# A change to a kernel

A Trainium2 kernel in raw Bass. Each change is traced through the code before it is run; then its result is given, and at the end why.

## The inputs

From the reference program:

~~~python
D_MODEL = 1024
BATCH = 1
SEQ = 1024
DEPTH = 1
ML_H = 4
ML_HD = D_MODEL // 8
ML_W = ML_H * ML_HD
ML_CONV = 4
ML_CHUNK = 64
ATT_H = 8
ATT_KV = 2
ATT_HD = 64
ATT_W = ATT_H * ATT_HD
WINDOW = 128
ATT_BLOCK = WINDOW
ROPE_THETA = 10000.0
MIX_W = ML_W + ATT_W
IN_COLS = 4 * ML_W + 2 * ML_H + ATT_W + 2 * ATT_KV * ATT_HD
D_FF = 2816
FFN_CONV = 3
N_MOD = 6
RMS_EPS = 1e-6
HEAD_DIM = 64
N_Q_HEADS = 8
N_KV_HEADS = 2
Q_PER_KV = N_Q_HEADS // N_KV_HEADS
ATTN_WIDTH = N_Q_HEADS * HEAD_DIM
KV_WIDTH = N_KV_HEADS * HEAD_DIM
ROPE_PAIRS = HEAD_DIM // 4
Q_BLOCK = 128
POOL_WINDOWS = (2, 4, 8, 16)
N_POOL_GROUPS = len(POOL_WINDOWS)
POOL_WIDTH = D_MODEL - ATTN_WIDTH
POOL_GROUP_DIM = POOL_WIDTH // N_POOL_GROUPS
MIX_WIDTH = ATTN_WIDTH + POOL_WIDTH
IN_WIDTH = ATTN_WIDTH + 2 * KV_WIDTH + POOL_WIDTH
D_FF_2 = ((8 * D_MODEL // 3 + 255) // 256) * 256
GRID_W = 64
EPS = 1e-6
_drawn_inputs = setup_inputs
def setup_inputs(seed=0):
    out = dict(first_inputs(seed))
    for name, value in second_inputs(seed + 1).items():
        if name != "x":
            out[name + "_2"] = value
    return out
def setup_inputs(seed=0):
    import zlib
    import numpy as np
    out = dict(_drawn_inputs(seed))
    spreads = {}
    factors = {'pre_mix_g': 3.751,
     'ml_conv_b': 8.0,
     'ml_i_b': 200.0,
     'ml_norm_g': 7.46,
     'attn_sinks': 8.0,
     'attn_norm_g': 4.042,
     'post_mix_g': 3.787,
     'pre_ffn_g': 2.773,
     'ffn_conv_b': 6.994,
     'post_ffn_g': 3.962,
     'norm1_g_2': 2.774,
     'q_norm_g_2': 8.0,
     'k_norm_g_2': 8.0,
     'pool_b_2': 6.442,
     'pool_scale_2': 3.127,
     'norm2_g_2': 7.709}
    for name, (base, spread) in spreads.items():
        noise = np.random.default_rng([zlib.crc32(name.encode()), seed]).standard_normal(out[name].shape)
        drawn = base * np.exp(spread * noise) if base else spread * noise
        out[name] = __import__('jax').numpy.asarray(drawn.astype(out[name].dtype))
    for name, factor in factors.items():
        out[name] = (out[name] * factor).astype(out[name].dtype)
    return out
~~~

## The kernel

This version passes the check below. Parts that the changes do not touch are left out, as marked.

~~~python
import math
from contextlib import ExitStack
import concourse.bass as bass
from concourse import mybir
F32 = mybir.dt.float32
F32R = mybir.dt.float32r
ALU = mybir.AluOpType
ACT = mybir.ActivationFunctionType
AX = mybir.AxisListType
P = 128
D = 1024
T = 1024
DK = D // P
NB = T // P
HALF = 512
# ... lines 16 to 19 left out
GATE_COL = 4 * ML_W
# ... lines 21 to 23 left out
RING = 4
RAW = 2
AHEAD = 2
# ... lines 27 to 48 left out
    def __init__(self, off, i=None, per=0):
        self.off, self.i, self.per = off, i, per
# ... lines 51 to 54 left out
    def half(self, mul=1, add=0):
        return At(self.off // 2, self.i, self.per // 2).val(mul, add)
# ... lines 57 to 67 left out
    def __init__(self, eng, sem, start):
        self.eng, self.sem, self.n, self.box = eng, sem, start[0], start
    def step(self, ins):
        ins.then_inc(self.sem, 1)
        self.n += 1
        self.box[0] = self.n
    def wait(self, back=0):
        if self.n - back > 0:
            self.eng.wait_ge(self.sem, self.n - back)
    def link(self, ins):
        self.step(ins)
        self.wait()
def block_kernel(nc, a, out):
    ctx = ExitStack()
    with ctx:
# ... lines 83 to 85 left out
        def sem(name):
            if name not in sems:
                sems[name] = cleared.pop() if cleared else ctx.enter_context(nc.semaphore(name))
            return sems[name]
# ... lines 90 to 97 left out
        par = sb("par", [P, 384])
        mod = sb("mod", [P, 48])
        coef = sb("coef", [P, 48])
        identF = sb("identF", [P, P])
        onesF = sb("onesF", [P, P])
# ... lines 103 to 105 left out
        small = sb("small", [P, 64])
        identR = sb("identR", [P, P], F32R)
# ... lines 108 to 113 left out
        with nc.sbuf_tensor("row_hi", [P, RING * D], F32) as row_hi:
            pass
        whi = sb("whi", [P, RING, D], F32R)
        with nc.sbuf_tensor("row_lo", [P, RING * D], F32) as row_lo:
            pass
        wlo = sb("wlo", [P, RING, D], F32R)
        with nc.sbuf_tensor("chunk_work", [P, DK * T], F32) as chunk_work:
            pass
        hhi = sb("hhi", [P, DK, T], F32R)
        with nc.sbuf_tensor("lead_work", [P, DK * T], F32) as lead_work:
            pass
        hlo = sb("hlo", [P, DK, T], F32R)
        cbuf = sb("cbuf", [P, 4, T])
# ... lines 127 to 144 left out
        ps = [ctx.enter_context(nc.psum_tensor(f"ps{i}", [P, T], F32)) for i in range(4)]
        up, down = ps[0:2], ps[2:4]
        quad = [up[0], up[1], down[0], down[1]]
        x_park = nc.dram_tensor("x_park", (P, DK, T), F32, kind="Internal").ap()
# ... lines 149 to 151 left out
        hi_done, lo_done = sem("weights_hi"), sem("weights_lo")
        used = sem("tiles_multiplied")
        up_free = sem("up_free")
        s_dve, s_pool = sem("dve_step"), sem("pool_step")
        dve_n, pool_n = [0], [0]
# ... lines 157 to 190 left out
        def split_lo(dve, w):
            dve.wait_ge(hi_done, w.val(add=1 + RAW))
            hi, lo, src = whi[:, w.off % RING, :], wlo[:, w.off % RING, :], raw[:, w.off % RAW, :]
            if head_kind(w):
                for b in range(2):
                    hi_b, lo_b, src_b = head_parts(hi, lo, src, head_kind(w), b)
                    ins = nc.vector.tensor_tensor(lo_b, src_b, hi_b.bitcast(F32), ALU.subtract)
# ... lines 198 to 225 left out
        def tile_source(w):
            o = w.off
            if o < T_OUT:
                r = o - T_IN
                shift = 20 if r < 2 else 14 if r < 6 else -6 if r < 14 else -2 if r < 18 else -10
# ... lines 231 to 241 left out
        def product(pe, acc, w):
            s = w.off % RING
            pe.wait_ge(lo_done, w.val(add=1 + RAW))
            for hf in range(2):
                tok = slice(hf * HALF, (hf + 1) * HALF)
                for k in range(DK):
                    ws = slice(k * P, (k + 1) * P)
# ... lines 249 to 253 left out
        def half(h):
            return slice(h * HALF, (h + 1) * HALF)
        def product_by_tiles(pe, acc, w, between, passed=None):
            s = w.off % RING
            pe.wait_ge(lo_done, w.val(add=1 + RAW))
            for k in range(DK):
                if k in between:
                    between[k]()
                ws = slice(k * P, (k + 1) * P)
# ... lines 263 to 271 left out
        def product_half(acc, w, h, ks=range(DK)):
            s, tok = w % RING, half(h)
            for k in ks:
                ws = slice(k * P, (k + 1) * P)
# ... lines 276 to 279 left out
        def par_col(name, j=0, n=1):
            return par[:, PAR[name] + j:PAR[name] + j + n]
        def sum_squares(acc, sq, first, last):
            for hf in range(2):
                tok = slice(hf * HALF, (hf + 1) * HALF)
                mm = nc.tensor.matmul(acc[:, tok], onesF[:, :], sq[:, tok], start=first, stop=last)
            return mm
        def reduce_ada(bank, at, acc):
            for j in range(DK):
# ... lines 289 to 320 stand in the diff
        qg_scaled = coef[:, 36:37]
        gbias, eps, sinks_in, csig = small[:, 18:19], small[:, 19:20], small[:, 24:32], small[:, 32:40]
        s_par, s_small, s_c = sem("params_loaded"), sem("small_loaded"), sem("c_loaded")
        s_x = [sem(f"x_loaded{i}") for i in range(2)]
        s_ada = [sem(f"ada_loaded{i}") for i in range(len(ada_slots))]
# ... lines 326 to 336 stand in the diff
            if k == 0:
                return nc.vector.tensor_scalar(acc, row, csil[:, 0:1], None, ALU.mult)
            return nc.vector.scalar_tensor_tensor(out=acc, in0=row, scalar=csil[:, k:k + 1], in1=acc,
                                                  op0=ALU.mult, op1=ALU.add)
        def modulate(seg, sums):
            return nc.vector.tensor_tensor(mod[:, seg * DK:(seg + 1) * DK], sums, par[:, seg * DK:(seg + 1) * DK], ALU.add)
        def gains(c, gain, seg):
            return nc.vector.scalar_tensor_tensor(out=coef[:, 8 * c:8 * c + 8], in0=mod[:, 8 * seg:8 * seg + 8],
                                                  scalar=1.0 if seg in (1, 4) else 0.0, in1=par_col(gain, 0, 8),
                                                  op0=ALU.add, op1=ALU.mult)
# ... lines 347 to 437 stand in the diff
                ch = Chain(pool, s_pool, pool_n)
                for m in (par_in, identF, onesF, pairF, pairQ, causal, selF, band):
                    ch.step(nc.gpsimd.memset(m[tuple([slice(None)] * len(m.shape))], 1.0 if m is onesF else 0.0))
                ch.step(nc.gpsimd.memset(eps, EPS))
                ch.wait()
# ... lines 443 to 450 left out
                for b in range(4):
                    rows_ = pairQ[32 * b:32 * b + 32, :].rearrange("p (s h x) -> p s h x", s=2, h=2)
                    ch.link(nc.gpsimd.memset(rows_[:, :, b % 2, :], 1.0))
                for b in range(2):
                    select(band[:, b, :], [[-1, 2 * P]], P, 1, fill=NEG, op=ALU.is_ge)
# ... lines 456 to 523 stand in the diff
                srcs = {"ffn_conv_w01": a["ffn_conv_w"][0, 0:2, :].rearrange("t (j p) -> (t j) p", p=P),
                        "ffn_conv_w2": a["ffn_conv_w"][0, 2:3, :].rearrange("t (j p) -> (t j) p", p=P),
# ... lines 526 to 528 left out
                for name, k in PAR_ROWS:
                    if not name.startswith("pad"):
                        src = srcs[name] if name in srcs else a[name].rearrange("a (j p) -> (a j) p", p=P)
                        act.dma_start(par_in[r % P:r % P + k, r // P, :], src).then_inc(s_par, 16)
# ... lines 533 to 584 stand in the diff
                self.scaled_y, self.keep, self.back_parts = scaled_y, keep, back_parts
                self.shifted = sem(name + "_shifted") if keep is not None and shift is not None else None
                self.src, self.gain, self.shift, self.full = src, gain, shift, full
                self.y, self.y_gain, self.x_in, self.x_back = y, y_gain, x_in, x_back
                self.rounds = 2 if y is not None else 1
                self.squared = [sem(f"{name}_squares{r}") for r in range(self.rounds)]
                self.added = [sem(f"{name}_squares_added{r}") for r in range(self.rounds)]
                self.summed = [sem(f"{name}_sums{r}") for r in range(self.rounds)]
                self.rstd_done = [sem(f"{name}_rstd{r}") for r in range(self.rounds)]
                self.log_done, self.logs = sem(name + "_logs"), 0
                self.scaled, self.op_hi, self.op_lo = (sem(name + x) for x in ("_scaled", "_hi", "_lo"))
                self.parked = sem(name + "_x_parked")
                if self.rounds == 2:
                    self.y_scaled, self.x_sum = (sem(name + x) for x in ("_y_scaled", "_added"))
            def operand(self, k, tok):
                return cbuf[:, k % 2, tok] if self.keep is None else self.keep[:, k, tok]
            def sums(self, r, h):
                return up[r][:, half(h)]
            def slot(self, r, k):
# ... lines 604 to 606 left out
            def count(self, r, k, h, first):
                full = self.full if r == 0 else 0
                last = DK if first == 0 else self.n_total(r)
# ... lines 610 to 639 left out
            def pe_sums(self, pe, r, h):
                first = self.n_total(r)
# ... lines 642 to 674 left out
            def dve_operands(self, dve, h, ks):
                tok, n0 = half(h), h * DK
                for k in ks:
# ... lines 678 to 685 left out
                    if k >= 1:
                        j = k - 1
                        dve.wait_ge(self.op_hi, n0 + j + 1)
                        if self.shift is None or self.shifted:
                            ins = nc.vector.tensor_tensor(hlo[:, j, tok], self.operand(j, tok),
                                                          hhi[:, j, tok].bitcast(F32), ALU.subtract)
                        else:
                            ins = nc.vector.scalar_tensor_tensor(
# ... lines 694 to 797 left out
        def exponents(dve, c):
            dve.wait_ge(rows_in[c // 2], 16)
            nc.vector.tensor_tensor(row_bc[:, :, tok(c)], row_bc[:, :, tok(c)],
                                    causal[:, :].unsqueeze(1).to_broadcast([P, ML_H, P]), ALU.add).then_inc(masked, 1)
# ... lines 802 to 809 left out
        def stage_heads(sp):
# ... lines 811 to 814 left out
            for h in range(2):
                src = [a[n][0].rearrange("(a b j) -> b a j", a=2, b=2) for n in ("q_norm_g_2", "k_norm_g_2")]
                dst = (head_gains[0].rearrange("(b h a j) -> h b a j", b=2, h=2, a=2)[h],
                       head_gains[1].rearrange("(h b a j) -> h b a j", b=2, h=2, a=2)[h])
# ... lines 819 to 827 stand in the diff
                    if n == 0:
# ... lines 829 to 839 left out
                if t == N_IN - 1:
                    sp.wait_ge(rows_stored, 16)
                    sp.wait_ge(late_reduced, 6 - ADA_FIRST)
# ... lines 843 to 846 left out
                    sp.wait_ge(gains_stored, 16)
# ... lines 848 to 854 stand in the diff
                for k in range(DK):
# ... lines 856 to 859 left out
            for t in range(2, N_IN):
                pe.wait_ge(up_free, t + 1)
# ... lines 862 to 878 left out
        def in_act(act):
            def rotate(r):
                if r:
                    act.wait_ge(rope_step, 3 * r)
                for quarter in (0, 32, 64, 96):
                    src, dst = slice(quarter, quarter + 32), slice(quarter ^ 32, (quarter ^ 32) + 32)
                    nc.scalar.activation(turned_sin[dst, :], cbuf[src, ROPED[r] % 4, :], ACT.Copy,
                                         scale=-1.0 if quarter & 32 else 1.0).then_inc(rotated, 1)
            norm_mix.act(act)
            act.wait_ge(gate_loaded, 32)
            nc.scalar.activation(gate_w[:, :, 0, :], gateF[:, :, :], ACT.Copy).then_inc(gate_hi, 1)
            for t in range(2):
                split_hi(act, At(t + AHEAD))
            for t in range(N_IN):
                if t >= 2:
                    split_hi(act, At(t + AHEAD))
                if 4 <= t < 8:
                    n = t - 4
                    act.wait_ge(rope_step, 3 * n + 6)
# ... lines 898 to 903 stand in the diff
                        nc.scalar.preload_act_table_set(LN_EXP)
# ... lines 905 to 911 left out
                if kind == "qkv":
                    if t >= 4:
                        act.wait_ge(spilled[t % 4], 16)
                    nc.scalar.activation(c, acc, ACT.Copy).then_inc(up_free, 1)
                    act.wait_ge(up_free, t + 3)
                    act.sem_inc(raw_copied, 1)
                elif kind == "conv":
# ... lines 919 to 923 left out
                    nc.scalar.activation(c, acc, ACT.Identity, scale=conv_w(t - 6, 3),
                                         bias=par_col("ml_conv_b", t - 6)).then_inc(tap, 1)
# ... lines 926 to 955 left out
        def in_dve(dve):
            n = [0]
            def link(ins):
                ins.then_inc(g_dve, 1)
                n[0] += 1
                dve.wait_ge(g_dve, n[0])
# ... lines 962 to 1085 left out
        weights_, key_tok, scaled = ([work(ML_H, P) for _ in range(2)] for _ in range(3))
# ... lines 1087 to 1110 left out
        c_turned, c_tokens, c_weights, c_values, c_gain = (
            sem("chunk_" + x) for x in ("turned", "tokens", "weights", "values", "gains"))
# ... lines 1113 to 1411 left out
                def pe(self, pe):
                    for c in range(NB):
                        mm = nc.tensor.transpose(down[0][:, c * P:(c + 1) * P], va[:, c * P:(c + 1) * P], identF[:, :])
                    mm.then_inc(S["vturned"], 1)
# ... lines 1416 to 1750 left out
                            nc.vector.tensor_copy(sink_pos, sinks_in).then_inc(S["sinks"], 1)
# ... lines 1752 to 1788 left out
            def __init__(self, keys):
                self.keys = keys
            def sp(self, sp, first_query):
                in_sp(sp)
                chunk_sp(sp, first_query)
# ... lines 1794 to 1804 left out
            def pe(self, pe):
                in_pe(pe)
                self.last_turn = chunk_pe(pe, self.keys)
                pe.wait_ge(c_scaled, NB)
# ... lines 1809 to 1817 left out
            def __init__(self):
                self.squared, self.added, self.summed, self.log_done, self.rstd_done = (
                    sem("mix_" + x) for x in ("squares", "squares_added", "sums", "logs", "rstd"))
                self.product = sem("mix_products")
                self.op_hi, self.op_lo, self.lows = sem("mix_hi"), sem("mix_lo"), DK + 4
                self.u0 = n_up[0]
# ... lines 1824 to 1827 left out
            def sums(self, h):
                return down[1][:, half(1)] if h == 0 else down[0][:, half(0)]
# ... lines 1830 to 1896 left out
            def low(self, dve, j):
                dve.wait_ge(self.op_hi, j + 1)
                nc.vector.tensor_tensor(hlo[:, j, :], self.tile(j), hhi[:, j, :].bitcast(F32), ALU.subtract)\
                  .then_inc(self.op_lo, 1)
# ... lines 1901 to 1922 left out
            def __init__(self, name, base, lead, norm, back):
                self.base, self.lead, self.norm, self.back = base, lead, norm, back
                self.u0 = n_up[0]
                n_up[0] += DK
                self.first_half = sem(name + "_first_halves")
            def sp(self, sp):
                sp.wait_ge(self.lead.op_lo, self.lead.lows)
                sp.dma_start(xt, x_park).then_inc(self.back, 16)
                for t in range(4, DK + 4):
                    load(sp, At(self.base + t), tile_source(At(self.base + t)))
# ... lines 1933 to 2027 left out
        kept = ar(32, DK, T)
# ... lines 2029 to 2053 left out
                self.down_sums = nc.dram_tensor(name + "_sums", (self.Q, P, HALF), F32, kind="Internal").ap()
# ... lines 2055 to 2079 left out
            def step(self, n, e):
                return 7 * n + (e if n else self.FIRST.index(e)) + 1
# ... lines 2082 to 2409 left out
                nc.vector.tensor_tensor(self.wl(e), self.weight(j, e), self.wh(e).bitcast(F32), ALU.subtract).then_inc(F["wlo"], 1)
# ... lines 2411 to 2419 left out
                nc.vector.tensor_tensor(self.hid[p], acc, g, ALU.mult).then_inc(self.F["first"], 1)
# ... lines 2421 to 2863 left out
                nc.vector.tensor_tensor(self.hid[p], v, g, ALU.mult).then_inc(self.F["first"], 1)
# ... lines 2865 to 3034 left out
        x_back = hhi[:, :, :].bitcast(F32)
# ... lines 3036 to 3050 left out
            def __init__(self):
                self.loaded, self.given, self.step, self.mean = (
                    sem("pool_" + x) for x in ("in", "given", "steps", "means"))
                self.product_done, self.biased, self.steps = sem("pool_out"), sem("pool_bias"), 0
            def sp(self, sp):
                sp.dma_start(edge_t, a["edge"]).then_inc(self.loaded, 16)
                sp.dma_start(pool_wt, a["pool_w_2"][0].rearrange("g c d -> c g d")).then_inc(self.loaded, 16)
            def link(self, pool, ins):
                ins.then_inc(self.step, 1)
                self.steps += 1
                pool.wait_ge(self.step, self.steps)
# ... lines 3062 to 3123 left out
        tables, squared, summed, logs, roots, normed, turned, stepped, q_hi, q_lo, passed = (
            sem("rope2_" + x) for x in ("tables", "squares", "sums", "logs", "rstd", "normed", "rotated", "steps",
                                        "hi", "lo", "passed"))
# ... lines 3127 to 3131 left out
            def __init__(self, keys):
                self.keys = keys
# ... lines 3134 to 3190 left out
                def turn():
                    pe.wait_ge(normed, 5)
                    self.keys.pe(pe)
# ... lines 3194 to 3339 left out
            def __init__(self):
                self.op_hi, self.op_lo, self.lows = sem("mix2_hi"), sem("mix2_lo"), DK
                self.order = (6, 7, 0, 1, 5, 2, 3, 4)
# ... lines 3343 to 3350 left out
            def low(self, dve, j):
                dve.wait_ge(self.op_hi, self.order.index(j) + 1)
                nc.vector.tensor_tensor(hlo[:, j, :], self.tile(j), hhi[:, j, :].bitcast(F32), ALU.subtract)\
                  .then_inc(self.op_lo, 1)
# ... lines 3355 to 3489 left out
            def __init__(self):
                self.turned, self.copied, self.stored = sem("out_turned"), sem("out_copied"), sem("out_stored")
                self.left, self.right = sem("out_left_turned"), sem("out_right_turned")
                self.right_copied, self.act_left, self.dve_left = sem("out_right_copied"), sem("out_act_left"), sem("out_dve_left")
# ... lines 3494 to 3499 left out
            def turn(self, o, k, b):
                return nc.tensor.transpose(o, xt[:, k, b * P:(b + 1) * P], identF[:, :])
# ... lines 3502 to 3585 left out
    given = {**{n: _np.ascontiguousarray(inputs[n]) for n in _INS}, "rope": rope, "edge": edge}
# ... lines 3587 to 3593 left out
~~~

## The check

Each version is built for the chip and then run in the instruction-level simulator with its race detector on. The run must end, and the outputs must be finite and agree with the reference within bounds. A version can fail by a data race, a semaphore race, a deadlock, NaN or inf, wrong values, a read of memory that it has not written, or a refusal by the build. The simulator fills memory that was never written with NaN and refuses most reads of bytes that still belong to an earlier tile.

## Change 1, to the kernel above

~~~diff
--- before.py
+++ after.py
@@ -289,32 +289,15 @@
                 mm = nc.tensor.matmul(bank[:, at + j:at + j + 1], acc[:, j * P:(j + 1) * P], onesF[:, 0:1],
                                       start=True, stop=True)
             return mm
-        def pair_products(pe, w, op_lo, u0, after_two=None):
-            for t in range(2):
-                pe.wait_ge(up_free, u0 + t + 1)
-                pe.wait_ge(lo_done, w + t + 1 + RAW)
-            for k in range(DK):
-                if k == 2 and after_two:
-                    after_two(pe)
-                pe.wait_ge(op_lo, k + 1)
-                for t in range(2):
-                    s = (w + t) % RING
-                    ws = slice(k * P, (k + 1) * P)
-                    for hf in range(2):
-                        tok = slice(hf * HALF, (hf + 1) * HALF)
-                        o = up[t][:, tok]
-                        nc.tensor.matmul(o, whi[:, s, ws], hhi[:, k, tok], start=(k == 0), stop=False)
-                        nc.tensor.matmul(o, whi[:, s, ws], hlo[:, k, tok], start=False, stop=False)
-                        mm = nc.tensor.matmul(o, wlo[:, s, ws], hhi[:, k, tok], start=False, stop=(k == DK - 1))
-                    if k == DK - 1:
-                        mm.then_inc(used, 1)
         xt = ar(0, DK, T)
         xin = ar(32, NB, D)
-        ada_acc = [ar(64, D), chunk_work[:, 7 * D:8 * D]]
-        ada_slots = [cbuf[:, i, :] for i in range(2)] + [chunk_work[:, i * D:(i + 1) * D] for i in range(7)]
-        ada_slots += [v[:, i * D:(i + 1) * D] for v in (row_hi, row_lo) for i in (2, 3)]
+        ada_acc = ar(64, D)
+        ada_slots = [chunk_work[:, i * D:(i + 1) * D] for i in range(DK)] + [cbuf[:, i, :] for i in range(2)]
+        ada_slots += [v[:, i * D:(i + 1) * D] for v in (row_hi, row_lo) for i in (2, 3)] + [xin[:, i, :] for i in range(2)]
         c_in = lead_work[0:DK, 7 * T:7 * T + P]
-        c_turned = up[1][:, 0:DK]
+        mod_sums, params_out = [down[1][:, 0:DK], down[0][:, 0:DK]], down[1][:, HALF:HALF + 384]
+        zeros = small[:, 56:64]
+        c_turned = down[1][:, T - DK:T]
         par_in = ar(68, 3, P)
         band = gateF[:, :, :].rearrange("p a b -> p (a b)").rearrange("p (b k) -> p b k", b=2)
         csil, sinks, qg, kg = small[:, 0:8], small[:, 8:16], small[:, 16:17], small[:, 17:18]
@@ -326,11 +309,40 @@
         ada_added, ada_reduced = sem("ada_added"), sem("ada_reduced")
         par_turned, par_copied, c_done = sem("params_turned"), sem("params_copied"), sem("c_turned")
         x_turned, x_copied, x_squared, x_summed = sem("x_turned"), sem("x_copied"), sem("x_squared"), sem("x_summed")
-        squares, x_sums = lead_work[:, :].rearrange("p (k t) -> p k t", t=T), up[0][:, :]
+        x_unit = lead_work[:, :].rearrange("p (k t) -> p k t", t=T)
+        square_out, square_sums, token_rstd = x_unit[:, DK - 2, :], small[:, 40:48], small[:, 48:56]
+        rstd_blocks, rstd_all = cbuf[:, 2, :], cbuf[:, 3, :]
+        rstd_sums = up[0][:, :]
+        turned_to = [up[1], down[0], up[0], up[1], down[0], up[1], down[0], up[1]]
+        x_copied_late, x_scaled = sem("x_copied_late"), sem("x_scaled")
+        rstd_logs, rstd_tokens, rstd_spread, rstd_kept = (sem("rstd_" + x) for x in ("logs", "tokens", "spread", "kept"))
+        ada_multiplied, sums_zero, mod_ready = sem("ada_multiplied"), sem("sums_zeroed"), sem("mod_ready")
         gate_zero, gate_loaded, gate_hi = sem("gate_zeroed"), sem("gate_loaded"), sem("gate_hi")
         sinks_scaled, c_sig, consts = sem("sinks_scaled"), sem("c_sigmoid"), sem("constants_made")
         n_par = sum(not n.startswith("pad") for n, _ in PAR_ROWS)
         ADA_FIRST = 2
+        ADA_PE = 13
+        def half_rows(n):
+            h, k = n // DK, n % DK
+            return a["w_ada"][0][k * P:(k + 1) * P, 0:2 * D].rearrange("p (s c) -> p s c", s=2)[:, :, h * HALF:(h + 1) * HALF]
+        def multiply_ada(pe, n):
+            sums = mod_sums[n // DK]
+            if n % DK == 0:
+                nc.tensor.matmul(sums, onesF[:, :], zeros, start=True, stop=False)
+            pe.wait_ge(s_ada[n], 16)
+            for j in range(DK):
+                mm = nc.tensor.matmul(sums[:, j:j + 1], ada_slots[n][:, j * P:(j + 1) * P], csil[:, n % DK:n % DK + 1],
+                                      start=False, stop=(n == DK - 1 and j == DK - 1))
+            mm.then_inc(ada_multiplied, 1)
+        def modulate_half(h):
+            def part(v):
+                return v.rearrange("p (s h j) -> p h s j", s=2, h=2)[:, h, :, :]
+            return nc.vector.tensor_tensor(part(mod[:, 0:2 * DK]),
+                                           mod_sums[h].rearrange("p (s j) -> p s j", s=2),
+                                           part(par[:, 0:2 * DK]), ALU.add)
+        def gains_half(h):
+            return nc.vector.scalar_tensor_tensor(out=coef[:, 4 * h:4 * h + 4], in0=mod[:, DK + 4 * h:DK + 4 * h + 4],
+                                                  scalar=1.0, in1=par_col("pre_mix_g", 4 * h, 4), op0=ALU.add, op1=ALU.mult)
         def ada_rows(seg, k):
             return a["w_ada"][0][k * P:(k + 1) * P, seg * D:(seg + 1) * D]
         def add_ada_row(acc, row, k):
@@ -347,91 +359,95 @@
         LN_EXP = "natural_log_exp_and_others"
         def coef_col(c, k):
             return coef[:, 8 * c + k:8 * c + k + 1]
-        class Norm:
-            def __init__(self, name, src, gain, shift, y=None, y_gain=None, x_in=None, x_back=None, given=None, park=True):
-                self.name, self.src, self.gain, self.shift = name, src, gain, shift
-                self.y, self.y_gain, self.x_in, self.x_back = y, y_gain, x_in, x_back
-                self.given, self.park = given, park
-                self.sq_done, self.sum_done = sem(name + "_squares"), sem(name + "_sums")
-                self.x_sum, self.log_done, self.rstd_done = sem(name + "_added"), sem(name + "_logs"), sem(name + "_rstd")
-                self.parked, self.scaled = sem(name + "_x_parked"), sem(name + "_scaled")
-                self.op_hi, self.op_lo = sem(name + "_hi"), sem(name + "_lo")
-                self.rounds = 2 if y is not None else 1
-                self.sums = [given] if y is None else [given, up[0][:, :]]
-                self.rstd = [cbuf[:, 2, :], cbuf[:, 3, :]]
+        class FirstNorm:
+            def __init__(self):
+                self.parked, self.scaled = sem("norm_mix_x_parked"), sem("norm_mix_scaled")
+                self.op_hi, self.op_lo = sem("norm_mix_hi"), sem("norm_mix_lo")
             def sp(self, sp):
-                if self.park:
-                    if self.y is not None:
-                        sp.wait_ge(self.x_sum, DK)
-                    sp.dma_start(x_park, self.src).then_inc(self.parked, 16)
-            def act_rstd(self, act, r):
-                nc.scalar.activation(self.rstd[r], self.sums[r], ACT.Ln, bias=eps, scale=1.0 / D).then_inc(self.log_done, 1)
-                act.wait_ge(self.log_done, r + 1)
-                nc.scalar.activation(self.rstd[r], self.rstd[r], ACT.Exp, scale=-0.5).then_inc(self.rstd_done, 1)
+                sp.dma_start(x_park, xt).then_inc(self.parked, 16)
+            def value(self, k):
+                return x_unit[:, 4 + k, :] if k < 4 else cbuf[:, k % 2, :]
+            def pe(self, pe):
+                for n in range(DK, DK + 3):
+                    multiply_ada(pe, n)
+                for t in range(2):
+                    pe.wait_ge(up_free, t + 1)
+                    pe.wait_ge(lo_done, t + 1 + RAW)
+                for k in range(DK):
+                    if k == 4:
+                        pe.wait_ge(ada_added, DK * 2 - ADA_PE)
+                        for j in range(DK):
+                            mm = nc.tensor.matmul(mod_sums[1][:, j:j + 1], ada_acc[:, j * P:(j + 1) * P],
+                                                  onesF[:, 0:1], start=False, stop=(j == DK - 1))
+                        mm.then_inc(ada_reduced, 1)
+                    pe.wait_ge(self.op_lo, k + 1)
+                    for t in range(2):
+                        ws = slice(k * P, (k + 1) * P)
+                        for hf in range(2):
+                            tok = slice(hf * HALF, (hf + 1) * HALF)
+                            o = up[t][:, tok]
+                            nc.tensor.matmul(o, whi[:, t, ws], hhi[:, k, tok], start=(k == 0), stop=False)
+                            nc.tensor.matmul(o, whi[:, t, ws], hlo[:, k, tok], start=False, stop=False)
+                            mm = nc.tensor.matmul(o, wlo[:, t, ws], hhi[:, k, tok], start=False, stop=(k == DK - 1))
+                        if k == DK - 1:
+                            mm.then_inc(used, 1)
+                    if k < ADA_PE - DK - 3:
+                        multiply_ada(pe, DK + 3 + k)
             def act(self, act):
-                last = self.rounds - 1
-                if last == 1:
-                    self.act_rstd(act, 0)
-                    for k in range(DK):
-                        act.wait_ge(self.x_sum, k + 1)
-                        if k >= 2:
-                            act.wait_ge(self.sum_done, k - 1)
-                        nc.scalar.activation(cbuf[:, k % 2, :], self.src[:, k, :], ACT.Square)\
-                          .then_inc(self.sq_done, 1)
-                    act.wait_ge(self.sum_done, DK)
                 for k in range(DK):
-                    act.wait_ge(self.scaled, last * DK + k + 1)
-                    if self.shift is None:
-                        ins = nc.scalar.activation(hhi[:, k, :], cbuf[:, k % 2, :], ACT.Copy)
+                    if k < 4:
+                        ins = nc.scalar.activation(hhi[:, k, :], x_unit[:, k, :], ACT.Identity, scale=coef_col(0, k),
+                                                   bias=mod[:, k:k + 1])
                     else:
-                        ins = nc.scalar.activation(hhi[:, k, :], cbuf[:, k % 2, :], ACT.Identity, bias=self.shift(k))
+                        act.wait_ge(self.scaled, k + 1)
+                        ins = nc.scalar.activation(hhi[:, k, :], self.value(k), ACT.Identity, bias=mod[:, k:k + 1])
                     ins.then_inc(self.op_hi, 1)
-                if self.park:
-                    act.wait_ge(self.parked, 16)
-            def pe(self, pe):
-                if self.rounds == 2:
-                    for k in range(DK):
-                        pe.wait_ge(self.sq_done, k + 1)
-                        sum_squares(self.sums[1], cbuf[:, k % 2, :], k == 0, k == DK - 1).then_inc(self.sum_done, 1)
-            def pe_pair(self, pe, w, u0):
-                pair_products(pe, w, self.op_lo, u0)
             def dve(self, dve):
-                src, y, last = self.src, self.y, self.rounds - 1
-                if y is not None:
-                    dve.wait_ge(self.rstd_done, 1)
-                    for k in range(DK + 1):
-                        if k < DK:
-                            nc.vector.scalar_tensor_tensor(out=y[:, k, :], in0=y[:, k, :], scalar=self.y_gain(k),
-                                                           in1=self.rstd[0], op0=ALU.mult, op1=ALU.mult)\
-                              .then_inc(self.scaled, 1)
-                        if k == 1:
-                            dve.wait_ge(self.x_back, 16)
-                        if k >= 1:
-                            dve.wait_ge(self.scaled, k)
-                            nc.vector.tensor_tensor(src[:, k - 1, :], self.x_in[:, k - 1, :], y[:, k - 1, :],
-                                                    ALU.add).then_inc(self.x_sum, 1)
-                dve.wait_ge(self.rstd_done, last + 1)
-                for k in range(DK + 1):
+                def value(k):
+                    if k < 4:
+                        ins = nc.vector.tensor_scalar(self.value(k), x_unit[:, k, :], coef_col(0, k), mod[:, k:k + 1],
+                                                      ALU.mult, ALU.add)
+                    else:
+                        if k >= 6:
+                            dve.wait_ge(self.op_lo, k - 1)
+                        ins = nc.vector.scalar_tensor_tensor(out=self.value(k), in0=xt[:, k, :], scalar=coef_col(0, k),
+                                                             in1=rstd_all, op0=ALU.mult, op1=ALU.mult)
+                    ins.then_inc(self.scaled, 1)
+                def low(k):
+                    dve.wait_ge(self.scaled, k + 1)
+                    dve.wait_ge(self.op_hi, k + 1)
+                    if k < 4:
+                        ins = nc.vector.tensor_tensor(hlo[:, k, :], self.value(k), hhi[:, k, :].bitcast(F32), ALU.subtract)
+                    else:
+                        ins = nc.vector.scalar_tensor_tensor(out=hlo[:, k, :], in0=self.value(k), scalar=mod[:, k:k + 1],
+                                                             in1=hhi[:, k, :].bitcast(F32), op0=ALU.add, op1=ALU.subtract)
+                    ins.then_inc(self.op_lo, 1)
+                def add_row(n):
+                    first = n == ADA_PE
+                    dve.wait_ge(s_ada[n], 16)
+                    if first:
+                        ins = nc.vector.tensor_scalar(ada_acc, ada_slots[n], csil[:, n % DK:n % DK + 1], None, ALU.mult)
+                    else:
+                        dve.wait_ge(ada_added, n - ADA_PE)
+                        ins = nc.vector.scalar_tensor_tensor(out=ada_acc, in0=ada_slots[n], scalar=csil[:, n % DK:n % DK + 1],
+                                                             in1=ada_acc, op0=ALU.mult, op1=ALU.add)
+                    ins.then_inc(ada_added, 1)
+                for k in range(4):
+                    value(k)
+                    low(k)
+                    if k >= 1:
+                        add_row(ADA_PE + k - 1)
+                dve.wait_ge(ada_reduced, 1)
+                modulate_half(1).then_inc(mod_ready, 1)
+                dve.wait_ge(mod_ready, 1)
+                gains_half(1).then_inc(mod_ready, 1)
+                dve.wait_ge(mod_ready, 2)
+                for k in range(4, DK + 1):
                     if k < DK:
-                        if k >= 2:
-                            dve.wait_ge(self.op_lo, k - 1)
-                        nc.vector.scalar_tensor_tensor(out=cbuf[:, k % 2, :], in0=src[:, k, :], scalar=self.gain(k),
-                                                       in1=self.rstd[last], op0=ALU.mult, op1=ALU.mult)\
-                          .then_inc(self.scaled, 1)
-                    if k >= 1:
-                        j = k - 1
-                        dve.wait_ge(self.op_hi, j + 1)
-                        if self.shift is None:
-                            ins = nc.vector.tensor_tensor(hlo[:, j, :], cbuf[:, j % 2, :],
-                                                          hhi[:, j, :].bitcast(F32), ALU.subtract)
-                        else:
-                            ins = nc.vector.scalar_tensor_tensor(
-                                out=hlo[:, j, :], in0=cbuf[:, j % 2, :], scalar=self.shift(j),
-                                in1=hhi[:, j, :].bitcast(F32), op0=ALU.add, op1=ALU.subtract)
-                        ins.then_inc(self.op_lo, 1)
-                if self.park:
-                    dve.wait_ge(self.parked, 16)
-        norm_mix = Norm("norm_mix", xt, lambda k: coef_col(0, k), lambda k: mod[:, k:k + 1], given=x_sums)
+                        value(k)
+                    if k > 4:
+                        low(k - 1)
+        norm_mix = FirstNorm()
         with nc.Block("setup") as block:
             @block.gpsimd
             def _(pool):
@@ -456,68 +472,65 @@
                     select(band[:, b, :], [[1, 2 * P]], -1, -1, fill=NEG, op=ALU.is_ge)
                 ch.link(nc.gpsimd.memset(band[:, 0, 0:P], NEG))
                 nc.gpsimd.memset(small[:, 20:21], 0.0).then_inc(consts, 1)
+                pool.dma_start(sinks_in, a["attn_sinks"].partition_broadcast(P)[:, 0, :]).then_inc(s_small, 16)
+                pool.dma_start(small[0:4, 18:19], a["ml_i_b"].rearrange("a p -> p a")).then_inc(s_small, 16)
+                pool.dma_start(small[32:36, 18:19], a["ml_f_b"].rearrange("a p -> p a")).then_inc(s_small, 16)
             @block.sync
             def _(sp):
                 sp.dma_start(c_in, a["c"].rearrange("a (j p) -> (a j) p", p=P)).then_inc(s_c, 16)
                 xv = a["x"][0].rearrange("(b p) d -> p b d", p=P)
                 for b in range(2):
                     sp.dma_start(xin[:, 4 * b:4 * b + 4, :], xv[:, 4 * b:4 * b + 4, :]).then_inc(s_x[b], 16)
-                def ada_load(n):
-                    slot = n % len(ada_slots)
-                    sp.dma_start(ada_slots[slot], ada_rows(n // DK, n % DK)).then_inc(s_ada[slot], 16)
-                for n in range(ADA_FIRST * DK):
-                    if n >= len(ada_slots):
-                        sp.wait_ge(ada_added, n - len(ada_slots) + 1)
-                    ada_load(n)
-                for w in range(RAW):
-                    load(sp, At(w), tile_source(At(w)))
-                sp.dma_start(sinks_in, a["attn_sinks"].partition_broadcast(P)[:, 0, :]).then_inc(s_small, 16)
-                sp.dma_start(small[0:4, 18:19], a["ml_i_b"].rearrange("a p -> p a")).then_inc(s_small, 16)
-                sp.dma_start(small[32:36, 18:19], a["ml_f_b"].rearrange("a p -> p a")).then_inc(s_small, 16)
-                sp.wait_ge(gate_zero, 1)
-                for g in range(2):
-                    src = a["w_in"][0].rearrange("(k p) c -> p k c", p=P)[:, :, GATE_COL + 4 * g:GATE_COL + 4 * g + 4]
-                    sp.dma_start(gateF[:, :, 32 * g:32 * g + 4], src).then_inc(gate_loaded, 16)
-                for w in range(RAW, 4):
-                    load(sp, At(w), tile_source(At(w)))
+                for n in range(2 * DK):
+                    if n == 4:
+                        for w in range(RAW):
+                            load(sp, At(w), tile_source(At(w)))
+                    if n == 2 * DK - 2:
+                        sp.wait_ge(x_turned, DK)
+                        sp.wait_ge(x_squared, NB)
+                    sp.dma_start(ada_slots[n].rearrange("p (s c) -> p s c", s=2), half_rows(n)).then_inc(s_ada[n], 16)
             @block.tensor
             def _(pe):
                 pe.sem_inc(used, RING)
                 pe.wait_ge(s_pool, 10)
                 pe.wait_ge(s_c, 16)
                 nc.tensor.transpose(c_turned, c_in, identF[0:DK, 0:DK]).then_inc(c_done, 1)
-                def params():
-                    pe.wait_ge(s_par, 16 * n_par)
-                    for c in range(3):
-                        mm = nc.tensor.transpose(up[1][:, HALF + c * P:HALF + (c + 1) * P], par_in[:, c, :], identF[:, :])
-                    mm.then_inc(par_turned, 1)
-                def turn(k):
-                    if k >= 2:
-                        pe.wait_ge(x_copied, k - 1)
-                    for b in range(NB):
-                        if k == 0 and b % 4 == 0:
-                            pe.wait_ge(s_x[b // 4], 16)
-                        mm = nc.tensor.transpose(down[k % 2][:, b * P:(b + 1) * P], xin[:, b, k * P:(k + 1) * P],
-                                                 identF[:, :])
-                    mm.then_inc(x_turned, 1)
-                def sums(k):
-                    pe.wait_ge(x_squared, k + 1)
-                    mm = sum_squares(x_sums, squares[:, k, :], k == 0, k == DK - 1)
-                    if k == DK - 1:
-                        mm.then_inc(x_summed, 1)
-                turn(0)
-                turn(1)
-                params()
-                for k in range(DK):
-                    if k + 2 < DK:
-                        turn(k + 2)
-                    sums(k)
-                    if k == 4:
-                        pe.wait_ge(ada_added, DK)
-                        reduce_ada(up[1], 0, ada_acc[0]).then_inc(ada_reduced, 1)
-                pe.wait_ge(par_copied, 1)
-                pe.wait_ge(ada_added, 2 * DK)
-                reduce_ada(up[1], HALF, ada_acc[1]).then_inc(ada_reduced, 1)
+                def turn(k, blocks):
+                    for b in blocks:
+                        mm = nc.tensor.transpose(turned_to[k][:, b * P:(b + 1) * P], xin[:, b, k * P:(k + 1) * P], identF[:, :])
+                    if blocks[-1] == NB - 1:
+                        mm.then_inc(x_turned, 1)
+                for b in range(2):
+                    pe.wait_ge(s_x[b], 16)
+                    for k in range(3):
+                        turn(k, range(4 * b, 4 * b + 4))
+                pe.wait_ge(sums_zero, 1)
+                pe.wait_ge(c_sig, 2)
+                multiply_ada(pe, 0)
+                pe.wait_ge(x_copied, 1)
+                turn(3, range(NB))
+                multiply_ada(pe, 1)
+                pe.wait_ge(s_par, 16 * n_par)
+                for c in range(3):
+                    mm = nc.tensor.transpose(params_out[:, c * P:(c + 1) * P], par_in[:, c, :], identF[:, :])
+                mm.then_inc(par_turned, 1)
+                pe.wait_ge(x_copied, 2)
+                turn(4, range(NB))
+                multiply_ada(pe, 2)
+                pe.wait_ge(x_copied, 4)
+                pe.wait_ge(rstd_spread, 1)
+                for hf in range(2):
+                    mm = nc.tensor.matmul(rstd_sums[:, half(hf)], onesF[:, :], rstd_blocks[:, half(hf)], start=True, stop=True)
+                mm.then_inc(x_summed, 1)
+                turn(5, range(NB))
+                multiply_ada(pe, 3)
+                pe.wait_ge(x_copied_late, 1)
+                turn(6, range(NB))
+                multiply_ada(pe, 4)
+                pe.wait_ge(x_copied_late, 2)
+                turn(7, range(NB))
+                for n in range(5, DK):
+                    multiply_ada(pe, n)
             @block.scalar
             def _(act):
                 act.wait_ge(s_pool, 1)
@@ -533,52 +546,67 @@
                     r += k
                 act.sem_inc(hi_done, RAW)
                 act.sem_inc(up_free, 2)
+                nc.scalar.preload_act_table_set(LN_EXP)
                 act.wait_ge(c_done, 1)
-                nc.scalar.activation(csig, c_turned, ACT.Sigmoid).then_inc(c_sig, 1)
-                nc.scalar.preload_act_table_set(LN_EXP)
-                act.wait_ge(consts, 1)
-                act.wait_ge(s_pool, pool_n[0])
-                nc.scalar.activation(identR[:, :], identF[:, :], ACT.Copy).then_inc(consts, 1)
-                nc.scalar.activation(bandR[:, :, :], band, ACT.Copy).then_inc(consts, 1)
-                for k in range(DK):
+                nc.scalar.activation(csig, c_turned, ACT.Exp, scale=-1.0).then_inc(c_sig, 1)
+                for b in range(NB):
+                    act.wait_ge(s_x[b // 4], 16)
+                    if b:
+                        act.wait_ge(x_squared, b)
+                    nc.scalar.activation(square_out, xin[:, b, :], ACT.Square, accum_out=square_sums[:, b:b + 1])\
+                      .then_inc(x_squared, 1)
+                    if b == 3:
+                        act.wait_ge(consts, 1)
+                        act.wait_ge(s_pool, pool_n[0])
+                        nc.scalar.activation(identR[:, :], identF[:, :], ACT.Copy).then_inc(consts, 1)
+                        nc.scalar.activation(bandR[:, :, :], band, ACT.Copy).then_inc(consts, 1)
+                act.wait_ge(x_squared, NB)
+                nc.scalar.activation(token_rstd, square_sums, ACT.Ln, bias=eps, scale=1.0 / D).then_inc(rstd_logs, 1)
+                act.wait_ge(rstd_logs, 1)
+                nc.scalar.activation(token_rstd, token_rstd, ACT.Exp, scale=-0.5).then_inc(rstd_tokens, 1)
+                for k in range(4, DK):
                     act.wait_ge(x_turned, k + 1)
-                    nc.scalar.activation(xt[:, k, :], down[k % 2][:, :], ACT.Copy).then_inc(x_copied, 1)
-                    act.wait_ge(x_copied, k + 1)
-                    nc.scalar.activation(squares[:, k, :], xt[:, k, :], ACT.Square).then_inc(x_squared, 1)
-                for w in range(AHEAD):
-                    split_hi(act, At(w))
-                act.wait_ge(x_summed, 1)
-                norm_mix.act_rstd(act, 0)
+                    if k == DK - 1:
+                        act.wait_ge(x_scaled, 4)
+                        nc.scalar.activation(rstd_all, rstd_sums, ACT.Copy).then_inc(rstd_kept, 1)
+                    nc.scalar.activation(xt[:, k, :], turned_to[k][:, :], ACT.Copy).then_inc(x_copied_late, 1)
+                    if 5 <= k < 5 + AHEAD:
+                        split_hi(act, At(k - 5))
             @block.vector
             def _(dve):
                 dve.sem_inc(lo_done, RAW)
+                ch = Chain(dve, s_dve, dve_n)
+                nc.vector.memset(zeros, 0.0).then_inc(sums_zero, 1)
                 dve.wait_ge(c_sig, 1)
-                ch = Chain(dve, s_dve, dve_n)
-                ch.link(nc.vector.tensor_tensor(csil, csig, c_turned, ALU.mult))
+                ch.link(nc.vector.tensor_scalar(csig, csig, 1.0, 1e37, ALU.add, ALU.min))
+                ch.link(nc.vector.reciprocal(csig, csig))
+                nc.vector.tensor_tensor(csil, csig, c_turned, ALU.mult).then_inc(c_sig, 1)
+                dve.wait_ge(s_small, 16 * 3)
+                nc.vector.tensor_scalar(sinks, sinks_in, -1.0, None, ALU.mult).then_inc(sinks_scaled, 1)
+                for k in range(4):
+                    dve.wait_ge(x_turned, k + 1)
+                    nc.vector.tensor_copy(xt[:, k, :], turned_to[k][:, :]).then_inc(x_copied, 1)
+                dve.wait_ge(rstd_tokens, 1)
+                nc.vector.tensor_tensor(rstd_blocks.rearrange("p (b t) -> p b t", t=P),
+                                        identF[:, :].unsqueeze(1).to_broadcast([P, NB, P]),
+                                        token_rstd.unsqueeze(2).to_broadcast([P, NB, P]), ALU.mult).then_inc(rstd_spread, 1)
+                dve.wait_ge(par_turned, 1)
+                nc.vector.tensor_copy(par[:, :], params_out).then_inc(par_copied, 1)
+                dve.wait_ge(x_summed, 1)
+                for k in range(4):
+                    if k == 0:
+                        dve.wait_ge(x_copied, 4)
+                    nc.vector.tensor_tensor(x_unit[:, k, :], xt[:, k, :], rstd_sums, ALU.mult).then_inc(x_scaled, 1)
                 dve.wait_ge(consts, 3)
                 nc.vector.memset(gateF[:, :, :], 0.0).then_inc(gate_zero, 1)
-                for n in range(ADA_FIRST * DK):
-                    slot, k = n % len(ada_slots), n % DK
-                    dve.wait_ge(s_ada[slot], 16 * (n // len(ada_slots) + 1))
-                    if k:
-                        dve.wait_ge(ada_added, n)
-                    add_ada_row(ada_acc[n // DK], ada_slots[slot], k).then_inc(ada_added, 1)
-                    if n == 3:
-                        dve.wait_ge(par_turned, 1)
-                        nc.vector.tensor_copy(par[:, :], up[1][:, HALF:HALF + 384]).then_inc(par_copied, 1)
-                    if n == 12:
-                        dve.wait_ge(par_copied, 1)
-                        dve.wait_ge(ada_reduced, 1)
-                        ch.link(modulate(0, up[1][:, 0:DK]))
                 for w in range(AHEAD):
                     split_lo(dve, At(w))
-                dve.wait_ge(ada_reduced, 2)
-                ch.link(modulate(1, up[1][:, HALF:HALF + DK]))
-                ch.step(gains(0, "pre_mix_g", 1))
+                dve.wait_ge(par_copied, 1)
                 ch.step(nc.vector.tensor_tensor(coef[:, 32:36], par_col("pool_b_2", 0, 4), par_col("pool_scale_2", 0, 4),
                                                 ALU.mult))
-                dve.wait_ge(s_small, 16 * 3)
-                nc.vector.tensor_scalar(sinks, sinks_in, -1.0, None, ALU.mult).then_inc(sinks_scaled, 1)
+                dve.wait_ge(ada_multiplied, DK)
+                ch.link(modulate_half(0))
+                ch.step(gains_half(0))
         class HalfNorm:
             def __init__(self, name, src, gain, shift, full, y=None, y_gain=None, x_in=None, x_back=None,
                          scaled_y=None, keep=None, back_parts=1):
@@ -819,9 +847,15 @@
                 for d, s in zip(dst, src):
                     sp.dma_start(d, s).then_inc(heads_staged, 16)
         def in_sp(sp):
-            norm_mix.sp(sp)
+            for w in range(RAW, 4):
+                load(sp, At(w), tile_source(At(w)))
+            sp.wait_ge(gate_zero, 1)
+            for g in range(2):
+                src = a["w_in"][0].rearrange("(k p) c -> p k c", p=P)[:, :, GATE_COL + 4 * g:GATE_COL + 4 * g + 4]
+                sp.dma_start(gateF[:, :, 32 * g:32 * g + 4], src).then_inc(gate_loaded, 16)
             sp.dma_start(cos_1, a["rope"][:, 0, :]).then_inc(tables_in, 16)
             sp.dma_start(sin_1, a["rope"][:, 1, :]).then_inc(tables_in, 16)
+            norm_mix.sp(sp)
             for t in range(4, N_IN + 4):
                 load(sp, At(t), tile_source(At(t)))
                 for n in late_at(t - 2):
@@ -848,7 +882,7 @@
                     for c in range(1, 4):
                         gain_load(sp, c)
         def in_pe(pe):
-            norm_mix.pe_pair(pe, 0, 0)
+            norm_mix.pe(pe)
             pe.wait_ge(gate_hi, 2)
             for hf in range(2):
                 tok = slice(hf * HALF, (hf + 1) * HALF)
@@ -898,6 +932,8 @@
                     if n >= 2:
                         act.wait_ge(hi_stored[n % 2], 32)
                         act.wait_ge(query_lo, n - 1)
+                    if n == 0:
+                        act.wait_ge(norm_mix.parked, 16)
                     nc.scalar.activation(query_hi_of[n % 2], cbuf[:, (t - 2) % 4, :], ACT.Copy).then_inc(query_hi, 1)
                 if t in (EXP_FROM + 1, EXP_FROM + 2):
                     if t == EXP_FROM + 1:
~~~

### Trace

1. Hunks in order.
   - Removes `pair_products`. Makes `ada_acc` one arena row, `ada_slots` 16 rows, and places `mod_sums`, `params_out`, `c_turned` in `down`.
   - Adds the rstd buffers (`cbuf` 2, 3, `up[0]`), new semaphores, `multiply_ada`, `modulate_half`, `gains_half`.
   - Replaces `Norm` by `FirstNorm`.
   - Setup: the small loads go to gpsimd; sync, tensor, scalar and vector streams are rewritten.
   - `in_sp` takes loads 2 and 3 and the gate loads; the park moves after the rope tables.
   - `in_pe` calls `norm_mix.pe`; `in_act` waits for `parked` at n = 0.

2. Slots. Rows 0..7 are `chunk_work`, 8 and 9 `cbuf` 0 and 1, 10 and 11 `row_hi` 2 and 3, 12 and 13 `row_lo` 2 and 3, 14 and 15 `xin` 0 and 1. That makes 16, each loaded once, with its own semaphore waited at 16. Could row 14 overwrite live `xin`? At n = 14 sync waits `x_turned` 8 and `x_squared` 8. All transposes and squares have read `xin` by then. Nothing before those counts waits for row 14 or 15, so no cycle forms.

3. PSUM in setup. Targets for k = 0..7 are up1, down0, up0, up1, down0, up1, down0, up1. `turn(3)` reuses up1 after `x_copied` 1, and `turn(4)` down0 after `x_copied` 2. `rstd_sums` takes up0 after `x_copied` 4, and `turn(5)` takes up1 after the same wait. `turn(6)` waits for late copy 1 (k = 4), `turn(7)` for late copy 2 (k = 5). Each reuse is ordered.

   Does down1 collide? `mod_sums[0]` is columns 0..7, first bank; `params_out` is 512..895 and `c_turned` 1016..1023, second bank. The parameter transposes follow `c_sig` 2, which the last reader of `c_turned` raises. The vector copy of `params_out` may overlap `multiply_ada`, in the other bank. Up0 is read by vector for `x_unit`, then by scalar only after `x_scaled` 4. No pair of engines shares a bank unordered.

4. Accumulation. `matmul(sums, onesF, zeros, start=True, stop=False)` clears the bank's bits, writes zero to 8 columns and sets their bits. The 64 column products of n = 0..7 use `start=False` and add. The Trainium skill's PSUM page says a matmul without `first_mm` adds where the bit is set, and that `last_mm` has no effect. No other start enters that bank while the group is open, so the partial sums survive. `zeros` is ready at `sums_zero` 1.

   The second group is in down0 from n = 8, after setup. Tensor takes n = 8, 9, 10, then 11 and 12 at k = 0 and 1, because `ADA_PE - DK - 3` is 2. Vector takes 13, 14 and 15 with scalars `csil` 5, 6, 7. `ada_added` reaches 3, exactly `DK * 2 - ADA_PE`. All 16 rows are counted once.

5. Layout. `half_rows` gives [P, 2, 512], so j = 0..3 is segment 0 and j = 4..7 segment 1, each in half h. `part` picks (s, j) of the same half from `mod` and `par`. `gains_half(1)` writes `coef[:, 4:8]` from `mod[:, 12:16]`. The indices agree.

6. The rstd path. Squares sum along a token's row into `square_sums[:, b]`; Ln then Exp yields one value per token. `rstd_blocks` is the identity times that value, and the ones product spreads token b*128+t to column b*128+t on all partitions. This matches x's transposed order. The sigmoid becomes 1/(1+exp(-c)) capped at 1e37 before the reciprocal, so it stays finite.

7. Setup cycles. Vector waits on other engines in order: `c_sig`, `s_small` 48, `x_turned` 1..4, `rstd_tokens`, `par_turned`, `x_summed`, `consts` 3, `hi_done` 3 and 4. Tensor reaches `turn(3)` after `x_copied` 1 and `rstd_spread` after `turn(4)`. Scalar's rstd needs only `xin` and the pool constants. Scalar's k = 7 copy waits `x_scaled` 4, which vector raises after `x_summed`. Finally vector waits `ada_multiplied` 8, raised by tensor's last setup loop. Everything drains.

8. `FirstNorm`, scalar against vector. Scalar's k = 0 reads `coef_col(0, 0)` and `mod` with no wait. Does anything order it after `gains_half(0)`? The printed code has only the end of `Block("setup")`. The end of the block likely does order the engines.

   `x_unit` shares storage with `hlo`. At k = 0, `value(0)` writes unit 4, scalar reads unit 0, and `low(0)` overwrites unit 0 only after `scaled` 1 and `op_hi` 1. Unit 4 becomes `hlo[4]` at `low(4)`, after vector's own `low(0)` and several completed waits. At k = 6 `value` reuses `cbuf` 0 after `op_lo` 5, which follows both readers of value 4. At k = 8 only `low(7)` runs.

9. Tensor against vector. Tensor waits `op_lo` 1..4, then `ada_added` 3 before `op_lo` 5. Vector does `low(3)` and `add_row(15)` before waiting `ada_reduced`. No cycle. Are `cbuf` 0 and 1 free for value 4 and 5? Rows 8 and 9 were multiplied before `ada_reduced`; matmuls complete in order. The same signal frees `row_hi` 2 and 3: scalar's `split_hi(At(2))` follows `scaled` 8, hence `ada_reduced`. `row_lo` 2 is covered likewise, and row 13 is read by vector itself, in `add_row(13)`, whose `ada_added` 1 vector waits for in `add_row(14)` before it writes `row_lo` 3.

10. `in_sp`. Loads 2 and 3 follow splits 0 and 1 from setup. The gate loads wait `gate_zero`, and scalar still waits `gate_loaded` 32. The rope tables enter `cos_1` and `sin_1` with no wait while rows 14 and 15 in `xin` and `ada_acc` are still in use. The lines placing those tables are left out, so an overlap cannot be read off.

11. The removed `parked` waits on scalar and vector. `query_hi_of` now has its own wait. Other early writes, `gate_w` and `turned_sin`, have left-out addresses. `gate_w` follows `scaled` 8, so it is safe against `xin` and `ada_acc`; whether it lies in `xt` is not shown. Late uses of `ada_acc` and the semaphore total are also left out.

12. Weighing. No printed line yields a fault: counts, banks and layouts all close. What remains is a possible race from arena placement of the rope tables or of early writes against the park, with wrong values far behind. The riskiest new access is `FirstNorm` writing `hlo` over `x_unit` while scalar reads it, closed by `dve.wait_ge(self.op_hi, k + 1)`. The forecast is a pass.

Verdict before the run: it passes the check (chance of passing: 69 in 100).

### Result

The version passed the check. It also gave the right result on a Trainium2 chip.

## Why change 1 passed

A near version failed with a data race:

~~~text
PsumBankConflict: PSUM bank conflict (core 0): DVE READ(ps0) and the earlier Activation READ(ps0) both use PSUM bank 0, partitions 0-31, and nothing orders them: the earlier instruction is Activation instruction #31 and engine DVE is only synchronized with Activation instructions through #29.
Prior Instruction I-353 : ACT Activation wait:S[x_summed]>=1 out=[dt.float32@cbuf_set+3072:[[4096, 128], [1, 1024]]] in=[dt.float32@ps0_set:[[1024, 128], [1, 1024]], 0, 1, 0] func=ActivationFunctionType.Copy  update:S[rstd_kept]++1
[cut]
~~~

From that version to this one:

~~~diff
--- before.py
+++ after.py
@@ -567,9 +567,9 @@
                 for k in range(4, DK):
                     act.wait_ge(x_turned, k + 1)
+                    if k == DK - 1:
+                        act.wait_ge(x_scaled, 4)
+                        nc.scalar.activation(rstd_all, rstd_sums, ACT.Copy).then_inc(rstd_kept, 1)
                     nc.scalar.activation(xt[:, k, :], turned_to[k][:, :], ACT.Copy).then_inc(x_copied_late, 1)
-                    if k == 4:
-                        act.wait_ge(x_summed, 1)
-                        nc.scalar.activation(rstd_all, rstd_sums, ACT.Copy).then_inc(rstd_kept, 1)
-                    elif k < 4 + 1 + AHEAD:
+                    if 5 <= k < 5 + AHEAD:
                         split_hi(act, At(k - 5))
             @block.vector
~~~

The place most likely to break is `rstd_sums`, which is `up[0][:, :]`. Vector reads it four times to make `x_unit`, and scalar reads it once to make `rstd_all`. The rule, from the PSUM skill page, is that two engines may not use one bank and quadrant at once, reads against reads included.

In the near version scalar issued `nc.scalar.activation(rstd_all, rstd_sums, ACT.Copy)` at k = 4 after only `act.wait_ge(x_summed, 1)`. Vector's multiplies wait on the same `x_summed`, so nothing ordered the two readers. The message names exactly this pair: a DVE READ of ps0 against I-353, the Activation with `wait:S[x_summed]>=1` that updates `rstd_kept`. The DVE instruction is not printed, but the four `x_unit` multiplies are vector's only reads of `up[0]` in setup after `x_summed`: its k = 2 copy ends before `x_copied` 4, which tensor awaits before writing `rstd_sums`.

This version moves the copy to k = 7 behind `act.wait_ge(x_scaled, 4)`. Each of vector's four multiplies raises `x_scaled` on completion, so scalar starts after the last. The delay costs no correctness: `rstd_all` is first read by `FirstNorm.dve` at k = 4, after setup. No cycle forms, because no wait that vector or tensor passes before those multiplies depends on scalar's copies from k = 4 on. The near version was not run on a chip; the skill page measured ScalarE-read with VectorE-read as an error there.

The trace in hindsight. Step 3 decided it: "Up0 is read by vector for `x_unit`, then by scalar only after `x_scaled` 4."

Step 7 is false in "Scalar's rstd needs only `xin` and the pool constants": scalar's queue first passes `act.wait_ge(c_done, 1)`, which tensor raises after `s_c`. Tensor meets that before any wait on scalar, so the conclusion stands.

Steps 10 and 11 rested on left-out arena addresses; the pass found no conflict from the rope tables or the removed `parked` waits in the simulator, and the chip run gave the right result. Step 12 named the `hlo` writes as riskiest, where the near version broke on `rstd_sums`.

To carry over. When a PSUM result gets a second reader on another engine, check that one reader waits for the other's completion; a shared wait on the producing matmul does not separate two reads of one bank.
